# A change to a kernel

A Trainium2 kernel in raw Bass. Each change is traced through the code before it is run; then its result is given, and at the end why.

## The inputs

From the reference program:

~~~python
D_MODEL = 1024
BATCH = 1
SEQ = 1024
DEPTH = 1
MIX_WIDTH = D_MODEL
ATT_WIDTH = MIX_WIDTH // 2
SGU_WIDTH = MIX_WIDTH - ATT_WIDTH
DIFF_HEADS = 4
DIFF_HEAD_DIM = ATT_WIDTH // DIFF_HEADS // 2
DIFF_VALUE_DIM = 2 * DIFF_HEAD_DIM
ROPE_DIM = DIFF_HEAD_DIM // 4
ROPE_THETA = 500000.0
QBLOCK = 128
SGU_GROUPS = 4
SGU_GROUP_WIDTH = SGU_WIDTH // SGU_GROUPS
CHUNK = 128
Q_COLS = DIFF_HEADS * 2 * DIFF_HEAD_DIM
K_COLS = DIFF_HEADS * 2 * DIFF_HEAD_DIM
V_COLS = DIFF_HEADS * DIFF_VALUE_DIM
IN_COLS = Q_COLS + K_COLS + V_COLS + 2 * SGU_WIDTH
N_GROUPS = 4
EXPERTS_PER_GROUP = 8
N_EXPERTS = N_GROUPS * EXPERTS_PER_GROUP
TOP_K_IN_GROUP = 2
D_FF_EXPERT = D_MODEL // 2
RMS_EPS = 1e-6
NEG_INF = -1e30
kernel_name = "hymba_diffattn_sgu_hmoe_layer"
~~~

The reference program's inputs, by name, type and shape:

~~~text
x: float32 [1, 1024, 1024]
positions: int32 [1, 1024]
norm_mix_g: float32 [1, 1024]
w_in: float32 [1, 1024, 2560]
q_norm_g: float32 [1, 64]
k_norm_g: float32 [1, 64]
lambda_q1: float32 [1, 64]
lambda_k1: float32 [1, 64]
lambda_q2: float32 [1, 64]
lambda_k2: float32 [1, 64]
diff_out_norm_g: float32 [1, 128]
sgu_ln_g: float32 [1, 512]
sgu_ln_b: float32 [1, 512]
sgu_w: float32 [1, 4, 128, 128]
sgu_b: float32 [1, 4, 128]
sgu_out_norm_g: float32 [1, 4, 128]
w_out: float32 [1, 1024, 1024]
norm_ffn_g: float32 [1, 1024]
router_group_w: float32 [1, 1024, 4]
router_group_b: float32 [1, 4]
router_expert_w: float32 [1, 1024, 32]
router_expert_b: float32 [1, 32]
expert_w_gate: float32 [1, 32, 1024, 512]
expert_w_up: float32 [1, 32, 1024, 512]
expert_w_down: float32 [1, 32, 512, 1024]
~~~

## The kernel

This version passes the check below. Parts that the changes do not touch are left out, as marked.

~~~python
from contextlib import ExitStack
import numpy as np
import concourse.bass as bass
from concourse import mybir
ALU = mybir.AluOpType
ACT = mybir.ActivationFunctionType
AX = mybir.AxisListType
F32 = mybir.dt.float32
F32R = mybir.dt.float32r
BF16 = mybir.dt.bfloat16
I32 = mybir.dt.int32
P = 128
BANK = 512
KB = 1024
D = 1024
SEQ = 1024
T = SEQ // P
KD = D // P
H = 4
DH = 64
QK = 2 * H
ROPE = DH // 4
HALF = ROPE // 2
THETA = 500000.0
G = 4
WB = 512
NB_IN, NB_OUT = 5, 2
EPS = 1e-6
LAMBDA_INIT = 0.2
NEG = -1e30
NG, EG = 4, 8
NE = NG * EG
F = 512
OVER = 2 * SEQ // P - 1
NT = NE + OVER + 2
NTHR = SEQ // P - 1
EMPTY = 1 << 20
SV, SU, Q, K, V = range(5)
COLUMN = {Q: 0, K: 1, V: 2, SU: 3, SV: 4}
STEPS_IN = NB_IN * KD
STEPS = STEPS_IN + NB_OUT * KD
CHUNKS = 6
AHEAD = 5
CHUNK = 3 * D * F // CHUNKS // P
PROBS = 4
RAW, RING = 8, 4
def build(nc, x, positions, norm_mix_g, w_in, q_norm_g, k_norm_g, lambda_q1, lambda_k1, lambda_q2,
          lambda_k2, diff_out_norm_g, sgu_ln_g, sgu_ln_b, sgu_w, sgu_b, sgu_out_norm_g, w_out,
# ... lines 49 to 51 left out
    with ctx:
        hn2_dram = nc.dram_tensor("hn2_rows", [SEQ, D], F32).ap()
        y_dram = nc.dram_tensor("expert_rows", [2 * SEQ, D], F32).ap()
        table_dram = nc.dram_tensor("slot_table", [P * NT, 2], I32).ap()
        base = -(-nc.sbuf_base // 64) * 64
        A = base + 31 * KB
        B = A + 64 * KB
        C = B + 80 * KB
        at_const = [base]
        def place(name, shape, dt, offset):
            return nc.alloc_sbuf_tensor_at(name, shape, dt, offset=offset)
        def const(name, shape, dt):
            size = int(np.prod(shape[1:])) * (2 if dt == BF16 else 4)
            t = place(name, shape, dt, at_const[0])
            at_const[0] += -(-size // 32) * 32
            assert at_const[0] <= A, name
            return t
        ident = const("ident", [P, P], F32)
        identb = const("identb", [P, P], BF16)
        causal = const("causal", [P, P], BF16)
        earlier = const("earlier", [P, P], BF16)
        onesb = const("onesb", [P, P], BF16)
        gmix = const("gmix", [P, D], F32)
        gffn = const("gffn", [P, D], F32)
        lng = const("lng", [P, WB], F32)
        lnb = const("lnb", [P, WB], F32)
        gsgu = const("gsgu", [P, WB], F32)
        gatt = const("gatt", [P, P], F32)
# ... lines 80 to 85 left out
        router = const("router", [P, KD, NG + NE], F32)
        rbias = const("rbias", [P, NG + NE], F32)
# ... lines 88 to 99 left out
        half = const("half", [P, QK], F32)
        sums = const("sums", [P, 2, QK], F32)
        inv = const("inv", [P, 2, QK], F32)
        sq = const("sq", [P, 2, WB], F32)
        rp = const("rp", [P, 4, QK, HALF], F32)
        nmax = const("nmax", [P, 2 * H * T], F32)
        lsum = const("lsum", [P, H * T, 2], F32)
# ... lines 107 to 111 left out
        kT = place("kT", [P, H, SEQ], F32, A + 16 * KB)
        att = place("att", [P, T, WB], F32, A + 32 * KB)
        h = place("h", [P, T, D], F32, A)
        hn2 = place("hn2", [P, 2, D], F32, A + 48 * KB)
        sq2 = place("sq2", [P, D], F32, A + 56 * KB)
        hnT2 = place("hnT2", [P, KD, P], F32, A + 32 * KB)
        actT_hi = place("actT_hi", [P, F // P, P], F32R, A + 36 * KB)
        actT_lo = place("actT_lo", [P, F // P, P], F32R, A + 52 * KB)
        q = place("q", [P, T, WB], F32, B)
# ... lines 121 to 123 left out
        su = place("su", [P, T, WB], F32, B + 64 * KB)
# ... lines 125 to 127 left out
        wsm = place("wsm", [P, G, P], F32, B + 32 * KB)
        prob = place("prob", [P, PROBS, 2, SEQ], F32, B)
        probT = place("probT", [P, 2, T, P], F32, B + 48 * KB)
        mix_hi = place("mix_hi", [P, KD, SEQ], F32R, B)
        mix_lo = place("mix_lo", [P, KD, SEQ], F32R, B + 32 * KB)
        w_raw = place("w_raw", [P, RAW, WB], F32, C)
        w_hi = place("w_hi", [P, RING, WB], F32R, C + 16 * KB)
        w_lo = place("w_lo", [P, RING, WB], F32R, C + 24 * KB)
        ew_raw = place("ew_raw", [P, CHUNKS, CHUNK], F32, B)
        ew_lo = place("ew_lo", [P, CHUNKS, CHUNK], F32R, B)
        ew_hi = place("ew_hi", [P, CHUNKS, CHUNK], F32R, B + CHUNKS * CHUNK * 4)
        xg = place("xg", [P, D], F32, C + 16 * KB)
# ... lines 140 to 145 left out
        R = A + 38 * KB
        at_r = [R]
        def scratch(name, shape, dt=F32):
            size = int(np.prod(shape[1:])) * (2 if dt == BF16 else 4)
            t = place(name, shape, dt, at_r[0])
            at_r[0] += -(-size // 32) * 32
            assert at_r[0] <= A + 48 * KB, name
            return t
        lg = scratch("lg", [P, T, NG + NE])
        r8 = {n: scratch(n, [P, T]) for n in ("gmax", "gsum", "pgrp", "grank", "m1", "r1", "m2", "r2", "dm", "e2",
                                                "den", "gate1", "gate2", "slot1", "slot2")}
        gd = scratch("gd", [P, T, NG])
# ... lines 158 to 189 left out
        PS = [ctx.enter_context(nc.psum_tensor(f"ps{i}", [P, 2 * BANK], F32)) for i in range(4)]
        def bank(i):
            return PS[i // 2][:, BANK * (i % 2):BANK * (i % 2) + BANK]
        def sem(name):
            return ctx.enter_context(nc.semaphore(name))
        gmix_in, small_in, hx_in = sem("gmix_in"), sem("small_in"), sem("hx_in")
        x_in = [sem(f"x_in{i}") for i in range(4)]
        w_in_sem = [sem(f"w_in{i}") for i in range(RAW)]
        dve_step, pool_step = sem("dve_step"), sem("pool_step")
# ... lines 199 to 203 left out
        w_hi_done, w_lo_done, w_used, acc_ready, acc_out = (
            sem(n) for n in ("w_hi_done", "w_lo_done", "w_used", "acc_ready", "acc_out"))
# ... lines 206 to 210 left out
        s_ready, max_done, exp_done, a_ready, a_turned, aT_done, o_ready, o_done = (
            sem(n) for n in ("s_ready", "max_done", "exp_done", "a_ready", "a_turned", "aT_done", "o_ready", "o_done"))
        att_done = sem("att_done")
        mix_turned, mix_hi_done, mix_lo_done = sem("mix_turned"), sem("mix_hi_done"), sem("mix_lo_done")
        h_ready, ss2_ready, hn2_ready = sem("h_ready"), sem("ss2_ready"), sem("hn2_ready")
        hn2_out = [sem("hn2_out0"), sem("hn2_out1")]
        h_turned, hT_done, logits, lg_done = sem("h_turned"), sem("hT_done"), sem("logits"), sem("lg_done")
        gd_ready, gexp_done, dm_ready, e2_done, cnt_ready, counted, slots_ready = (
# ... lines 219 to 222 left out
        ew_hi_done, ew_lo_done = sem("ew_hi_done"), sem("ew_lo_done")
# ... lines 224 to 230 left out
        x_t = x[0].rearrange("(t p) d -> t p d", p=P)
        out_t = out[0].rearrange("(t p) d -> t p d", p=P)
        y_t = y_dram.rearrange("(c t p) d -> t p c d", p=P, t=T)
        w_cols = [COLUMN[j] for j in range(NB_IN)]
        def w_slice(s):
            if s < STEPS_IN:
                c = w_cols[s // KD]
                return w_in[0, (s % KD) * P:(s % KD + 1) * P, c * WB:(c + 1) * WB]
            s -= STEPS_IN
            return w_out[0, (s % KD) * P:(s % KD + 1) * P, s // KD * WB:(s // KD + 1) * WB]
        def expert_chunk(e, c):
            w = (expert_w_gate, expert_w_up, expert_w_down)[c // 2]
            rows = w.shape[2] // 2
            return w[0, bass.ds(e, 1), (c % 2) * rows:(c % 2 + 1) * rows, :].rearrange("o (k p) n -> p (o k) n", p=P)
        def by_row(ew, c):
            return ew[:, c, :].rearrange("p (k n) -> p k n", n=F if c < 4 else D)
        SMALL = [(lng[:, :], sgu_ln_g.broadcast_to([P, WB])), (lnb[:, :], sgu_ln_b.broadcast_to([P, WB])),
# ... lines 248 to 260 left out
        def done_groups(u):
            return sum(-(-(w // H + 1) // 4) for w in range(u + 1))
        block = ctx.enter_context(nc.Block())
        @block.sync
        def _(sp):
# ... lines 266 to 270 left out
            for s in range(STEPS):
                if s == RAW:
                    for dst, src in SMALL:
                        sp.dma_start(dst, src, allow_slow_non_contiguous=True).then_inc(small_in, 16)
                if s >= RAW:
                    sp.wait_ge(w_lo_done, s - RAW + 1)
                sp.dma_start(w_raw[:, s % RAW, :], w_slice(s)).then_inc(w_in_sem[s % RAW], 16)
                if s == STEPS - 1 - RING:
                    sp.wait_ge(mix_turned, 1)
                    sp.dma_start(h[:, :, :], x[0].rearrange("(t p) d -> p t d", p=P)).then_inc(hx_in, 16)
            sp.wait_ge(w_used, STEPS)
            for c in range(CHUNKS):
                sp.dma_start(by_row(ew_raw, c), expert_chunk(0, c)).then_inc(ew_in[c], 16)
            with sp.Fori(0, NE - 1) as i:
                for c in range(CHUNKS):
                    sp.wait_ge(chunk_used, CHUNKS * i + c + 1)
                    sp.dma_start(by_row(ew_raw, c), expert_chunk(i + 1, c)).then_inc(ew_in[c], 16)
            sp.wait_ge(eid_ready, 2)
            with sp.Fori(0, OVER) as o:
                e = sp.value_load(eidi[0:1, 0, bass.ds(o, 1)], min_val=0, max_val=NE)
# ... lines 291 to 303 left out
        def _(pool):
            steps = [0]
            def link(ins):
                steps[0] += 1
                ins.then_inc(pool_step, 1)
                pool.wait_ge(pool_step, steps[0])
# ... lines 310 to 323 left out
            def rstd(dst, src, n):
                link(pool.tensor_scalar(dst, src, 1.0 / n, EPS, ALU.mult, ALU.add))
                return pool.tensor_tensor(dst, dst, half[:, 0:dst.shape[1]], ALU.pow)
# ... lines 327 to 369 left out
            def squares(i):
                m, t = normed[i]
                if m is su:
                    pool.wait_ge(sg_gated, 2 * G if t >= T // 2 else G)
                else:
                    pool.wait_ge(o_done, H * (t + 1))
                pool.tensor_tensor(sq[:, i % 2, :], m[:, t, :], m[:, t, :], ALU.mult).then_inc(sq_done, 1)
# ... lines 377 to 391 left out
            for t in range(T):
                pool.wait_ge(ss2_ready, t + 1)
                rstd(rs2[:, t:t + 1], ss2[:, t:t + 1], D).then_inc(rs2_ready, 1)
            pool.wait_ge(w_used, STEPS)
            pool.memset(init[:, :], EMPTY).then_inc(init_ready, 1)
            pool.wait_ge(init_ready, 1)
            pool.dma_start(table_dram.rearrange("(p a) c -> p (a c)", p=P), init[:, :]).then_inc(table_init, 16)
# ... lines 399 to 436 left out
            def tile(n):
                pool.wait_ge(rows_turned, n + 1)
                pool.tensor_copy(idx2[:, :], slots[:, bass.ds(n - 1, 1), 1]).then_inc(idx2_set, 1)
                fetch_rows(n + 1, idx1_set, n)
                pool.wait_ge(slots_in, 16)
                pool.wait_ge(ya_done, n)
                pool.wait_ge(yb_done, n)
                pool.wait_ge(idx2_set, n)
                pool.indirect_dma_start(
                    out=y_dram, out_offset=bass.IndirectOffsetOnAxis(ap=idx2[:, 0:1], axis=0),
                    in_=y[:, :], in_offset=None,
                    bounds_check=last_row, oob_is_err=False).then_inc(y_out, 16)
                pool.wait_ge(rows_in, 16 * n + 32)
                pool.wait_ge(y_out, 16 * n)
# ... lines 451 to 464 left out
        def _(act):
            def copy(dst, src):
                return nc.scalar.activation(dst, src, ACT.Copy)
            def square_x(t):
                act.wait_ge(x_in[t % 4], 16 * (t // 4 + 1))
                if t:
                    act.wait_ge(ss_ready, t)
                nc.scalar.activation(sq1[:, :], xin[:, t % 4, :], ACT.Square,
                                     accum_out=ss[:, t:t + 1]).then_inc(ss_ready, 1)
            def split_w(s):
                act.wait_ge(w_in_sem[s % RAW], 16 * (s // RAW + 1))
                if s >= RING:
                    act.wait_ge(w_used, s - RING + 1)
                copy(w_hi[:, s % RING, :], w_raw[:, s % RAW, :]).then_inc(w_hi_done, 1)
# ... lines 479 to 492 left out
            def evacuate(j):
                for t in range(T):
                    if t < T - 1:
                        act.wait_ge(acc_ready, (T - 1) * j + t + 1)
                    else:
                        act.wait_ge(w_used, KD * (j + 1))
                    dst = {SV: sv, SU: su, Q: q, K: k, V: v}[j]
                    nc.scalar.activation(dst[:, t, :], bank(t), ACT.Gelu if j in (SV, SU) else ACT.Copy)\
                        .then_inc(acc_out, 1)
            for s in range(STEPS_IN):
                if s % KD == KD - 1:
                    evacuate(s // KD)
                split_w(s + RING)
            for t in range(T):
                act.wait_ge(qk_turned, 2 * t + 1)
                copy(qT[:, :, P * t:P * t + P], bank(6).rearrange("p (h n) -> p h n", n=P)).then_inc(qT_done, 1)
            def exponentials(u, m):
                n = u // H + 1
                act.wait_ge(max_done, 2 * u + m + 1)
                if u >= PROBS:
                    act.wait_ge(a_turned, done_groups(u - PROBS))
                nc.scalar.activation(prob[:, u % PROBS, m, 0:P * n], PS[(2 * u + m) % 3][:, 0:P * n], ACT.Exp,
                                     bias=nmax[:, 2 * u + m:2 * u + m + 1],
                                     accum_out=lsum[:, u, m:m + 1]).then_inc(exp_done, 1)
            def turned_out(u, group):
                w = min(4, u // H + 1 - 4 * group)
                act.wait_ge(a_turned, done_groups(u - 1) + group + 1)
                if u >= 2:
                    act.wait_ge(o_ready, u - 1)
                copy(probT[:, u % 2, 4 * group:4 * group + w, :],
                     bank(6)[:, 0:P * w].rearrange("p (k n) -> p k n", n=P)).then_inc(aT_done, 1)
            exponentials(0, 0)
            exponentials(0, 1)
            for u in range(H * T):
                if u + 1 < H * T:
# ... lines 528 to 530 left out
                    exponentials(u + 1, 1)
                if u >= H * T // 2:
                    turned_out(u, 1)
            for t in range(T):
                act.wait_ge(mix_turned, t + 1)
                copy(mix_hi[:, :, P * t:P * t + P], PS[t % 2][:, :].rearrange("p (k n) -> p k n", n=P))\
                    .then_inc(mix_hi_done, 1)
            for s in range(STEPS_IN + RING, STEPS):
                split_w(s)
            for t in range(T):
                act.wait_ge(h_ready, T + t + 1)
                if t:
                    act.wait_ge(ss2_ready, t)
                nc.scalar.activation(sq2[:, :], h[:, t, :], ACT.Square,
                                     accum_out=ss2[:, t:t + 1]).then_inc(ss2_ready, 1)
            for t in range(T):
                act.wait_ge(hn2_ready, t + 1)
                act.dma_start(hn2_dram[P * t:P * t + P, :], hn2[:, t % 2, :]).then_inc(hn2_out[t % 2], 16)
                act.wait_ge(h_turned, t + 1)
                if t:
                    act.wait_ge(logits, t)
                copy(hnT2[:, :, :], PS[t % 2][:, :].rearrange("p (k n) -> p k n", n=P)).then_inc(hT_done, 1)
            act.wait_ge(gd_ready, 1)
            nc.scalar.activation(gexp[:, :, :], gd[:, :, :], ACT.Exp).then_inc(gexp_done, 1)
            act.wait_ge(dm_ready, 1)
            nc.scalar.activation(r8["e2"][:, :], r8["dm"][:, :], ACT.Exp).then_inc(e2_done, 1)
            def split_chunks(i, chunks):
                for c in chunks:
                    act.wait_ge(ew_in[c], 16 * i + 16)
                    copy(ew_hi[:, c, :], ew_raw[:, c, :]).then_inc(ew_hi_done, 1)
            def turn_rows(i):
                act.wait_ge(rows_turned, i + 1)
                copy(xT_hi[:, :, :], PS[1][:, :].rearrange("p (k n) -> p k n", n=P)).then_inc(xT_hi_done, 1)
            def tile(i, ahead):
                act.wait_ge(chunk_used, CHUNKS * i + 2)
                nc.scalar.activation(gact[:, :], bank(0), ACT.Silu).then_inc(silu_done, 1)
                split_chunks(i, range(AHEAD, CHUNKS))
                act.wait_ge(hid_turned, i + 1)
                copy(actT_hi[:, :, :], bank(4).rearrange("p (k n) -> p k n", n=P)).then_inc(actT_hi_done, 1)
                turn_rows(i + 1)
                if ahead:
                    split_chunks(i + 1, range(AHEAD - 1))
                act.wait_ge(chunk_used, CHUNKS * i + CHUNKS)
                act.wait_ge(idx2_set, i + 1)
                copy(y[:, 0:BANK], bank(6)).then_inc(ya_done, 1)
                if ahead:
                    split_chunks(i + 1, range(AHEAD - 1, AHEAD))
            act.wait_ge(w_used, STEPS)
            split_chunks(0, range(AHEAD))
            turn_rows(0)
            with act.Fori(0, NE - 1) as i:
# ... lines 582 to 590 left out
        def _(dve):
            steps = [0]
            def link(ins):
                steps[0] += 1
                ins.then_inc(dve_step, 1)
                dve.wait_ge(dve_step, steps[0])
            def residual(j):
                dve.wait_ge(hx_in, 16)
                for t in range(T):
                    if t < T - 1:
                        dve.wait_ge(acc_ready, (T - 1) * (NB_IN + j) + t + 1)
                    else:
                        dve.wait_ge(w_used, STEPS_IN + KD * (j + 1))
                    dst = h[:, t, WB * j:WB * j + WB]
                    dve.tensor_tensor(dst, bank(t), dst, ALU.add).then_inc(h_ready, 1)
            def take_logits(t):
                dve.wait_ge(logits, t + 1)
                dve.tensor_tensor(lg[:, t, :], bank(4 + t % 2)[:, 0:NG + NE], rbias[:, :], ALU.add).then_inc(lg_done, 1)
            dve.wait_ge(gmix_in, 16)
            def scale_x(t):
                dve.wait_ge(rs_ready, t + 1)
                if t >= 2:
                    dve.wait_ge(x_turned, t - 1)
                dve.scalar_tensor_tensor(out=xs[:, t % 2, :], in0=xin[:, t % 4, :], scalar=rs[:, t:t + 1],
                                         in1=gmix[:, :], op0=ALU.mult, op1=ALU.mult).then_inc(xs_ready, 1)
            def lower(dst, turned, hi, t):
                return dve.tensor_tensor(dst[:, :, P * t:P * t + P],
                                         turned.rearrange("p (k n) -> p k n", n=P),
                                         hi[:, :, P * t:P * t + P].bitcast(F32), ALU.subtract)
# ... lines 620 to 625 left out
            def split_w(s):
                dve.wait_ge(w_hi_done, s + 1)
                dve.tensor_tensor(w_lo[:, s % RING, :], w_raw[:, s % RAW, :], w_hi[:, s % RING, :].bitcast(F32),
                                  ALU.subtract).then_inc(w_lo_done, 1)
# ... lines 630 to 637 left out
            ROUND = 1.5 * 2.0 ** 23
# ... lines 639 to 645 left out
            LIM = 3.1415925
# ... lines 647 to 658 left out
            def layer_norm(t):
                dve.wait_ge(acc_out, T * SV + t + 1)
                if t:
                    dve.wait_ge(mv_ready, t)
                link(dve.bn_stats(stat[:, :], sv[:, t, :]))
                dve.bn_aggr(mv[:, t, :], stat[:, :]).then_inc(mv_ready, 1)
            def sum_squares(i):
                dve.wait_ge(sq_done, i + 1)
                dve.reduce_sum(sums[:, i % 2, 0:H], sq[:, i % 2, :].rearrange("p (g d) -> p g d", d=P),
                               AX.X).then_inc(sums_done, 1)
            def item(n):
                return (q, k)[n // T][:, n % T, :].rearrange("p (g d) -> p g d", d=DH)
# ... lines 671 to 679 left out
            def scale(n):
                dve.wait_ge(inv_done, n + 1)
                link(dve.tensor_tensor(item(n), item(n), inv[:, n % 2, :].unsqueeze(2).broadcast_to([P, QK, DH]),
                                       ALU.mult))
                dve.tensor_tensor(item(n), item(n), (gq, gk)[n // T][:, :].unsqueeze(1).broadcast_to([P, QK, DH]),
                                  ALU.mult).then_inc(scaled, 1)
            dve.wait_ge(consts_done, 2)
            for s in range(STEPS_IN):
                j, t = s // KD, s % KD
                split_w(s + RING)
                if j == SV + 1:
                    layer_norm(t)
                if j > Q:
# ... lines 693 to 708 left out
            def maximum(u, m):
                n = u // H + 1
                dve.wait_ge(s_ready, 2 * u + m + 1)
                dve.tensor_reduce(nmax[:, 2 * u + m:2 * u + m + 1], PS[(2 * u + m) % 3][:, 0:P * n], AX.X, ALU.max,
                                  negate=True).then_inc(max_done, 1)
            def combine(u):
# ... lines 715 to 719 left out
                dve.scalar_tensor_tensor(out=prob[:, u % PROBS, 0, 0:P * n], in0=prob[:, u % PROBS, 1, 0:P * n],
                                         scalar=mixc[:, u:u + 1], in1=prob[:, u % PROBS, 0, 0:P * n],
                                         op0=ALU.mult, op1=ALU.add).then_inc(a_ready, 1)
            def head_out(u):
                t, hd = u // H, u % H
                dve.wait_ge(o_ready, u + 1)
                dve.tensor_scalar(att[:, t, P * hd:P * hd + P], bank(7)[:, 0:P], linv[:, u, 0:1], None, ALU.mult)\
                    .then_inc(o_done, 1)
            maximum(0, 0)
            maximum(0, 1)
            maximum(1, 0)
            for u in range(H * T):
# ... lines 732 to 737 left out
                    head_out(u - 2)
                if H <= u < H + T:
                    sum_squares(u - H)
                if u % H == 3 and u > 3 * H:
                    sum_squares(T + u // H - 3)
            head_out(H * T - 2)
            head_out(H * T - 1)
            for i in range(3, 0, -1):
                sum_squares(2 * T - i)
            for t in range(T):
                dve.wait_ge(mix_hi_done, t + 1)
                lower(mix_lo, PS[t % 2][:, :], mix_hi, t).then_inc(mix_lo_done, 1)
            for s in range(STEPS_IN + RING, STEPS):
                if s - RING == STEPS_IN + KD - 1:
                    residual(0)
                split_w(s)
            residual(1)
            for t in range(T):
                dve.wait_ge(rs2_ready, t + 1)
                if t >= 2:
                    dve.wait_ge(hn2_out[t % 2], 16 * (t // 2))
                    dve.wait_ge(h_turned, t - 1)
                dve.scalar_tensor_tensor(out=hn2[:, t % 2, :], in0=h[:, t, :], scalar=rs2[:, t:t + 1],
                                         in1=gffn[:, :], op0=ALU.mult, op1=ALU.mult).then_inc(hn2_ready, 1)
                if t:
                    take_logits(t - 1)
            take_logits(T - 1)
            dve.wait_ge(lg_done, T)
            dve.wait_ge(rtab, 8)
            R8 = {n: m[:, :] for n, m in r8.items()}
            def over(m, shape):
                return m.unsqueeze(2).broadcast_to(shape)
# ... lines 770 to 839 left out
            def split_chunks(i, chunks):
                for c in chunks:
                    dve.wait_ge(ew_hi_done, CHUNKS * i + c + 1)
                    dve.tensor_tensor(ew_lo[:, c, :], ew_raw[:, c, :], ew_hi[:, c, :].bitcast(F32), ALU.subtract)\
                        .then_inc(ew_lo_done, 1)
            def turn_rows(i):
                dve.wait_ge(xT_hi_done, i + 1)
                dve.tensor_tensor(xT_lo[:, :, :], PS[1][:, :].rearrange("p (k n) -> p k n", n=P),
                                  xT_hi[:, :, :].bitcast(F32), ALU.subtract).then_inc(xT_lo_done, 1)
            def tile(i, ahead):
                split_chunks(i, range(AHEAD, CHUNKS))
                dve.wait_ge(chunk_used, CHUNKS * i + 4)
                dve.wait_ge(silu_done, i + 1)
                dve.tensor_tensor(hid[:, :], bank(1), gact[:, :], ALU.mult).then_inc(hid_done, 1)
                dve.wait_ge(actT_hi_done, i + 1)
                dve.tensor_tensor(actT_lo[:, :, :], bank(4).rearrange("p (k n) -> p k n", n=P),
                                  actT_hi[:, :, :].bitcast(F32), ALU.subtract).then_inc(actT_lo_done, 1)
                turn_rows(i + 1)
                if ahead:
                    split_chunks(i + 1, range(AHEAD - 1))
                dve.wait_ge(chunk_used, CHUNKS * i + CHUNKS)
                dve.wait_ge(idx2_set, i + 1)
                dve.tensor_copy(y[:, BANK:], bank(7)).then_inc(yb_done, 1)
                if ahead:
                    split_chunks(i + 1, range(AHEAD - 1, AHEAD))
# ... lines 865 to 882 left out
        def _(pe):
            pe.wait_ge(made, 5)
            def turn(dst, src, n=KD):
                for b in range(n):
                    ins = pe.transpose(dst[:, P * b:P * b + P], src[:, P * b:P * b + P], ident[:, :])
                return ins
# ... lines 889 to 898 left out
            def project(s, hi, lo):
                j, kk = s // KD, s % KD
                pe.wait_ge(w_lo_done, s + 1)
                for t in range(T):
                    if kk == 0 and j and j != NB_IN:
                        if j < NB_IN:
                            pe.wait_ge(acc_out, T * (j - 1) + t + 1)
                        else:
                            pe.wait_ge(h_ready, t + 1)
                    if s == 0 and t == 7:
                        pe.wait_ge(ws_out, 1)
                    rows = slice(P * t, P * t + P)
                    w = w_hi[:, s % RING, :]
                    pe.matmul(bank(t), lo[:, kk, rows], w, start=(kk == 0), stop=False)
                    pe.matmul(bank(t), hi[:, kk, rows], w_lo[:, s % RING, :], start=False, stop=False)
                    ins = pe.matmul(bank(t), hi[:, kk, rows], w, start=False, stop=(kk == KD - 1))
                    if kk == KD - 1 and t < T - 1:
                        ins.then_inc(acc_ready, 1)
                ins.then_inc(w_used, 1)
            for s in range(STEPS_IN):
                project(s, hn_hi, hn_lo)
            pe.wait_ge(sv_done, T)
            for i in range(2 * G):
# ... lines 922 to 952 left out
            def turn_weights(u, group):
                pe.wait_ge(a_ready, u + 1)
                before = done_groups(u - 1) + group
                if before:
                    pe.wait_ge(aT_done, before)
                turn(bank(6), prob[:, u % PROBS, 0, BANK * group:], min(4, u // H + 1 - 4 * group))\
                    .then_inc(a_turned, 1)
            def values(u):
                n, hd = u // H + 1, u % H
                if u:
                    pe.wait_ge(o_done, u)
                pe.wait_ge(aT_done, done_groups(u))
                for b in range(n):
                    ins = pe.matmul(bank(7)[:, 0:P], probT[:, u % 2, b, :], v[:, b, P * hd:P * hd + P],
                                    start=(b == 0), stop=(b == n - 1))
                ins.then_inc(o_ready, 1)
# ... lines 969 to 977 left out
                if u:
                    values(u - 1)
            values(H * T - 1)
            for t in range(T):
                pe.wait_ge(att_done, t + 1)
                pe.wait_ge(sg_done, t + 1)
                pe.wait_ge(exp_done, 2 * H * T)
                if t >= 2:
                    pe.wait_ge(mix_lo_done, t - 1)
                turn(PS[t % 2][:, 0:BANK], att[:, t, :], H)
                turn(PS[t % 2][:, BANK:], su[:, t, :], G).then_inc(mix_turned, 1)
            pe.wait_ge(mix_lo_done, T)
            pe.wait_ge(o_done, H * T)
            for s in range(STEPS_IN, STEPS):
                project(s, mix_hi, mix_lo)
            pe.wait_ge(h_ready, 2 * T)
            for t in range(T):
                pe.wait_ge(hn2_ready, t + 1)
                if t >= 2:
                    pe.wait_ge(hT_done, t - 1)
                turn(PS[t % 2][:, :], hn2[:, t % 2, :]).then_inc(h_turned, 1)
                pe.wait_ge(hT_done, t + 1)
                if t >= 2:
                    pe.wait_ge(lg_done, t - 1)
                for b in range(KD):
                    ins = pe.matmul(bank(4 + t % 2)[:, 0:NG + NE], hnT2[:, b, :], router[:, b, :],
                                    start=(b == 0), stop=(b == KD - 1))
                ins.then_inc(logits, 1)
            pe.wait_ge(cnt_ready, 1)
            flat = cnt[:, :, :].rearrange("p t e -> p (t e)")
            pe.matmul(bank(6)[:, 0:T * NE], earlier[:, :], flat, start=True, stop=True)
            pe.matmul(bank(7)[:, 0:T * NE], onesb[:, :], flat, start=True, stop=True).then_inc(counted, 1)
            def turn_rows(i, part):
                if part == 0:
                    pe.wait_ge(rows_in, 16 * i + 16)
                cols = slice(BANK * part, BANK * part + BANK)
                ins = turn(PS[1][:, cols], xg[:, cols], KD // 2)
                if part:
                    ins.then_inc(rows_turned, 1)
            def product(dst, hi, lo, w_hi, w_lo, first, last):
                pe.matmul(dst, hi, w_hi, start=first, stop=False)
                pe.matmul(dst, hi, w_lo, start=False, stop=False)
                return pe.matmul(dst, lo, w_hi, start=False, stop=last)
            def tile(i):
                pe.wait_ge(xT_lo_done, i + 1)
                for side in range(2):
                    for kk in range(KD):
                        c, row = 2 * side + kk // (KD // 2), kk % (KD // 2)
                        if row == 0:
                            pe.wait_ge(ew_lo_done, CHUNKS * i + c + 1)
                        ins = product(bank(side), xT_hi[:, kk, :], xT_lo[:, kk, :], by_row(ew_hi, c)[:, row, :],
                                      by_row(ew_lo, c)[:, row, :], kk == 0, kk == KD - 1)
                        if row == KD // 2 - 1:
                            ins.then_inc(chunk_used, 1)
                turn_rows(i + 1, 0)
                pe.wait_ge(hid_done, i + 1)
                turn(bank(4), hid[:, :], F // P).then_inc(hid_turned, 1)
                turn_rows(i + 1, 1)
                pe.wait_ge(actT_hi_done, i + 1)
                for kk in range(F // P):
                    c, row = 4 + kk // 2, kk % 2
                    if row == 0:
                        pe.wait_ge(ew_lo_done, CHUNKS * i + c + 1)
                    for b in range(2):
                        cols = slice(BANK * b, BANK * b + BANK)
                        for w in (ew_hi, ew_lo):
                            pe.matmul(bank(6 + b), actT_hi[:, kk, :], by_row(w, c)[:, row, cols],
                                      start=(kk == 0 and w is ew_hi), stop=False)
                pe.wait_ge(actT_lo_done, i + 1)
                for kk in range(F // P):
                    for b in range(2):
                        ins = pe.matmul(bank(6 + b), actT_lo[:, kk, :],
                                        by_row(ew_hi, 4 + kk // 2)[:, kk % 2, BANK * b:BANK * b + BANK],
                                        start=False, stop=(kk == F // P - 1))
                    if kk % 2:
                        ins.then_inc(chunk_used, 1)
# ... lines 1054 to 1064 left out
_INS = ["x", "positions", "norm_mix_g", "w_in", "q_norm_g", "k_norm_g", "lambda_q1", "lambda_k1", "lambda_q2",
# ... lines 1066 to 1068 left out
def kernel(**inputs):
# ... lines 1070 to 1075 left out
    for name in _INS:
        a = _np.ascontiguousarray(inputs[name])
        arrays[f"in_{name}"] = a
        args.append(nc.dram_tensor(f"in_{name}", a.shape, _mybir.dt.from_np(a.dtype), kind="ExternalInput").ap())
    args.append(nc.dram_tensor("out_0", (1, SEQ, D), F32, kind="ExternalOutput").ap())
# ... lines 1081 to 1084 left out
~~~

## The check

Each version is built for the chip and then run in the instruction-level simulator with its race detector on. The run must end, and the outputs must be finite and agree with the reference within bounds. A version can fail by a data race, a semaphore race, a deadlock, NaN or inf, wrong values, a read of memory that it has not written, or a refusal by the build. The simulator fills memory that was never written with NaN and refuses most reads of bytes that still belong to an earlier tile.

## Change 1, to the kernel above

~~~diff
--- before.py
+++ after.py
@@ -24,7 +24,7 @@
 THETA = 500000.0
 G = 4
 WB = 512
-NB_IN, NB_OUT = 5, 2
+NB_IN = 5
 EPS = 1e-6
 LAMBDA_INIT = 0.2
 NEG = -1e30
@@ -37,12 +37,11 @@
 EMPTY = 1 << 20
 SV, SU, Q, K, V = range(5)
 COLUMN = {Q: 0, K: 1, V: 2, SU: 3, SV: 4}
-STEPS_IN = NB_IN * KD
-STEPS = STEPS_IN + NB_OUT * KD
+STEPS = NB_IN * KD
 CHUNKS = 6
 AHEAD = 5
 CHUNK = 3 * D * F // CHUNKS // P
-PROBS = 4
+PROBS = 3
 RAW, RING = 8, 4
 def build(nc, x, positions, norm_mix_g, w_in, q_norm_g, k_norm_g, lambda_q1, lambda_k1, lambda_q2,
           lambda_k2, diff_out_norm_g, sgu_ln_g, sgu_ln_b, sgu_w, sgu_b, sgu_out_norm_g, w_out,
@@ -71,8 +70,10 @@
         causal = const("causal", [P, P], BF16)
         earlier = const("earlier", [P, P], BF16)
         onesb = const("onesb", [P, P], BF16)
+        at_gmix = at_const[0]
         gmix = const("gmix", [P, D], F32)
         gffn = const("gffn", [P, D], F32)
+        at_ln = at_const[0]
         lng = const("lng", [P, WB], F32)
         lnb = const("lnb", [P, WB], F32)
         gsgu = const("gsgu", [P, WB], F32)
@@ -100,6 +101,7 @@
         half = const("half", [P, QK], F32)
         sums = const("sums", [P, 2, QK], F32)
         inv = const("inv", [P, 2, QK], F32)
+        at_sq = at_const[0]
         sq = const("sq", [P, 2, WB], F32)
         rp = const("rp", [P, 4, QK, HALF], F32)
         nmax = const("nmax", [P, 2 * H * T], F32)
@@ -112,9 +114,10 @@
         kT = place("kT", [P, H, SEQ], F32, A + 16 * KB)
         att = place("att", [P, T, WB], F32, A + 32 * KB)
         h = place("h", [P, T, D], F32, A)
-        hn2 = place("hn2", [P, 2, D], F32, A + 48 * KB)
-        sq2 = place("sq2", [P, D], F32, A + 56 * KB)
-        hnT2 = place("hnT2", [P, KD, P], F32, A + 32 * KB)
+        hn2 = place("hn2", [P, 2, D], F32, B + 48 * KB)
+        sq2 = place("sq2", [P, D], F32, at_gmix)
+        hnT2 = place("hnT2", [P, KD, P], F32, at_ln)
+        lg = place("lg", [P, T, NG + NE], F32, at_sq)
         actT_hi = place("actT_hi", [P, F // P, P], F32R, A + 36 * KB)
         actT_lo = place("actT_lo", [P, F // P, P], F32R, A + 52 * KB)
         q = place("q", [P, T, WB], F32, B)
@@ -128,11 +131,15 @@
         wsm = place("wsm", [P, G, P], F32, B + 32 * KB)
         prob = place("prob", [P, PROBS, 2, SEQ], F32, B)
         probT = place("probT", [P, 2, T, P], F32, B + 48 * KB)
-        mix_hi = place("mix_hi", [P, KD, SEQ], F32R, B)
-        mix_lo = place("mix_lo", [P, KD, SEQ], F32R, B + 32 * KB)
+        mix_hi = place("mix_hi", [P, 2, KD, P], F32R, B)
+        mix_lo = place("mix_lo", [P, 2, KD, P], F32R, B + 8 * KB)
         w_raw = place("w_raw", [P, RAW, WB], F32, C)
         w_hi = place("w_hi", [P, RING, WB], F32R, C + 16 * KB)
         w_lo = place("w_lo", [P, RING, WB], F32R, C + 24 * KB)
+        wo_raw = place("wo_raw", [P, KD, D], F32, C)
+        wo_lo = place("wo_lo", [P, KD, D], F32R, C)
+        wo_hi = [place(f"wo_hi{kk}", [P, D], F32R, at + 4 * KB * (kk % n)) for kk, (at, n) in
+                 enumerate(4 * [(A + 48 * KB, 4)] + 2 * [(B + 24 * KB, 2)] + 2 * [(B + 56 * KB, 2)])]
         ew_raw = place("ew_raw", [P, CHUNKS, CHUNK], F32, B)
         ew_lo = place("ew_lo", [P, CHUNKS, CHUNK], F32R, B)
         ew_hi = place("ew_hi", [P, CHUNKS, CHUNK], F32R, B + CHUNKS * CHUNK * 4)
@@ -151,7 +158,6 @@
             at_r[0] += -(-size // 32) * 32
             assert at_r[0] <= A + 48 * KB, name
             return t
-        lg = scratch("lg", [P, T, NG + NE])
         r8 = {n: scratch(n, [P, T]) for n in ("gmax", "gsum", "pgrp", "grank", "m1", "r1", "m2", "r2", "dm", "e2",
                                                 "den", "gate1", "gate2", "slot1", "slot2")}
         gd = scratch("gd", [P, T, NG])
@@ -192,7 +198,8 @@
             return PS[i // 2][:, BANK * (i % 2):BANK * (i % 2) + BANK]
         def sem(name):
             return ctx.enter_context(nc.semaphore(name))
-        gmix_in, small_in, hx_in = sem("gmix_in"), sem("small_in"), sem("hx_in")
+        gmix_in, small_in, wo_in = sem("gmix_in"), sem("small_in"), sem("wo_in")
+        hx_in = [sem(f"hx_in{t}") for t in range(T)]
         x_in = [sem(f"x_in{i}") for i in range(4)]
         w_in_sem = [sem(f"w_in{i}") for i in range(RAW)]
         dve_step, pool_step = sem("dve_step"), sem("pool_step")
@@ -212,6 +219,7 @@
             sem(n) for n in ("s_ready", "max_done", "exp_done", "a_ready", "a_turned", "aT_done", "o_ready", "o_done"))
         att_done = sem("att_done")
         mix_turned, mix_hi_done, mix_lo_done = sem("mix_turned"), sem("mix_hi_done"), sem("mix_lo_done")
+        wo_hi_done, wo_lo_done, mixed = sem("wo_hi_done"), sem("wo_lo_done"), sem("mixed")
         h_ready, ss2_ready, hn2_ready = sem("h_ready"), sem("ss2_ready"), sem("hn2_ready")
         hn2_out = [sem("hn2_out0"), sem("hn2_out1")]
         h_turned, hT_done, logits, lg_done = sem("h_turned"), sem("hT_done"), sem("logits"), sem("lg_done")
@@ -233,11 +241,8 @@
         y_t = y_dram.rearrange("(c t p) d -> t p c d", p=P, t=T)
         w_cols = [COLUMN[j] for j in range(NB_IN)]
         def w_slice(s):
-            if s < STEPS_IN:
-                c = w_cols[s // KD]
-                return w_in[0, (s % KD) * P:(s % KD + 1) * P, c * WB:(c + 1) * WB]
-            s -= STEPS_IN
-            return w_out[0, (s % KD) * P:(s % KD + 1) * P, s // KD * WB:(s // KD + 1) * WB]
+            c = w_cols[s // KD]
+            return w_in[0, (s % KD) * P:(s % KD + 1) * P, c * WB:(c + 1) * WB]
         def expert_chunk(e, c):
             w = (expert_w_gate, expert_w_up, expert_w_down)[c // 2]
             rows = w.shape[2] // 2
@@ -275,10 +280,12 @@
                 if s >= RAW:
                     sp.wait_ge(w_lo_done, s - RAW + 1)
                 sp.dma_start(w_raw[:, s % RAW, :], w_slice(s)).then_inc(w_in_sem[s % RAW], 16)
-                if s == STEPS - 1 - RING:
-                    sp.wait_ge(mix_turned, 1)
-                    sp.dma_start(h[:, :, :], x[0].rearrange("(t p) d -> p t d", p=P)).then_inc(hx_in, 16)
             sp.wait_ge(w_used, STEPS)
+            sp.dma_start(wo_raw[:, :, :], w_out[0].rearrange("(k p) n -> p k n", p=P)).then_inc(wo_in, 16)
+            sp.wait_ge(s_ready, 2 * H * T)
+            for t in range(T):
+                sp.dma_start(h[:, t, :], x_t[t]).then_inc(hx_in[t], 16)
+            sp.wait_ge(mixed, 2 * T)
             for c in range(CHUNKS):
                 sp.dma_start(by_row(ew_raw, c), expert_chunk(0, c)).then_inc(ew_in[c], 16)
             with sp.Fori(0, NE - 1) as i:
@@ -392,7 +399,7 @@
             for t in range(T):
                 pool.wait_ge(ss2_ready, t + 1)
                 rstd(rs2[:, t:t + 1], ss2[:, t:t + 1], D).then_inc(rs2_ready, 1)
-            pool.wait_ge(w_used, STEPS)
+            pool.wait_ge(mixed, 2 * T)
             pool.memset(init[:, :], EMPTY).then_inc(init_ready, 1)
             pool.wait_ge(init_ready, 1)
             pool.dma_start(table_dram.rearrange("(p a) c -> p (a c)", p=P), init[:, :]).then_inc(table_init, 16)
@@ -499,10 +506,11 @@
                     dst = {SV: sv, SU: su, Q: q, K: k, V: v}[j]
                     nc.scalar.activation(dst[:, t, :], bank(t), ACT.Gelu if j in (SV, SU) else ACT.Copy)\
                         .then_inc(acc_out, 1)
-            for s in range(STEPS_IN):
+            for s in range(STEPS):
                 if s % KD == KD - 1:
                     evacuate(s // KD)
-                split_w(s + RING)
+                if s + RING < STEPS:
+                    split_w(s + RING)
             for t in range(T):
                 act.wait_ge(qk_turned, 2 * t + 1)
                 copy(qT[:, :, P * t:P * t + P], bank(6).rearrange("p (h n) -> p h n", n=P)).then_inc(qT_done, 1)
@@ -521,6 +529,7 @@
                     act.wait_ge(o_ready, u - 1)
                 copy(probT[:, u % 2, 4 * group:4 * group + w, :],
                      bank(6)[:, 0:P * w].rearrange("p (k n) -> p k n", n=P)).then_inc(aT_done, 1)
+            act.wait_ge(wo_in, 16)
             exponentials(0, 0)
             exponentials(0, 1)
             for u in range(H * T):
@@ -531,25 +540,33 @@
                     exponentials(u + 1, 1)
                 if u >= H * T // 2:
                     turned_out(u, 1)
-            for t in range(T):
+                if 2 * H <= u < 2 * H + KD:
+                    copy(wo_hi[u - 2 * H][:, :], wo_raw[:, u - 2 * H, :]).then_inc(wo_hi_done, 1)
+            def upper_mixed(t):
                 act.wait_ge(mix_turned, t + 1)
-                copy(mix_hi[:, :, P * t:P * t + P], PS[t % 2][:, :].rearrange("p (k n) -> p k n", n=P))\
+                copy(mix_hi[:, t % 2, :, :], PS[0][:, :].rearrange("p (k n) -> p k n", n=P))\
                     .then_inc(mix_hi_done, 1)
-            for s in range(STEPS_IN + RING, STEPS):
-                split_w(s)
-            for t in range(T):
-                act.wait_ge(h_ready, T + t + 1)
+            def second_norm(t):
+                act.wait_ge(h_ready, 2 * t + 2)
                 if t:
                     act.wait_ge(ss2_ready, t)
                 nc.scalar.activation(sq2[:, :], h[:, t, :], ACT.Square,
                                      accum_out=ss2[:, t:t + 1]).then_inc(ss2_ready, 1)
-            for t in range(T):
+            def norm_out(t):
                 act.wait_ge(hn2_ready, t + 1)
                 act.dma_start(hn2_dram[P * t:P * t + P, :], hn2[:, t % 2, :]).then_inc(hn2_out[t % 2], 16)
                 act.wait_ge(h_turned, t + 1)
                 if t:
                     act.wait_ge(logits, t)
-                copy(hnT2[:, :, :], PS[t % 2][:, :].rearrange("p (k n) -> p k n", n=P)).then_inc(hT_done, 1)
+                copy(hnT2[:, :, :], PS[1][:, :].rearrange("p (k n) -> p k n", n=P)).then_inc(hT_done, 1)
+            upper_mixed(0)
+            for t in range(T + 1):
+                if t:
+                    second_norm(t - 1)
+                if t + 1 < T:
+                    upper_mixed(t + 1)
+                if t:
+                    norm_out(t - 1)
             act.wait_ge(gd_ready, 1)
             nc.scalar.activation(gexp[:, :, :], gd[:, :, :], ACT.Exp).then_inc(gexp_done, 1)
             act.wait_ge(dm_ready, 1)
@@ -575,7 +592,7 @@
                 copy(y[:, 0:BANK], bank(6)).then_inc(ya_done, 1)
                 if ahead:
                     split_chunks(i + 1, range(AHEAD - 1, AHEAD))
-            act.wait_ge(w_used, STEPS)
+            act.wait_ge(mixed, 2 * T)
             split_chunks(0, range(AHEAD))
             turn_rows(0)
             with act.Fori(0, NE - 1) as i:
@@ -594,18 +611,15 @@
                 steps[0] += 1
                 ins.then_inc(dve_step, 1)
                 dve.wait_ge(dve_step, steps[0])
-            def residual(j):
-                dve.wait_ge(hx_in, 16)
-                for t in range(T):
-                    if t < T - 1:
-                        dve.wait_ge(acc_ready, (T - 1) * (NB_IN + j) + t + 1)
-                    else:
-                        dve.wait_ge(w_used, STEPS_IN + KD * (j + 1))
-                    dst = h[:, t, WB * j:WB * j + WB]
-                    dve.tensor_tensor(dst, bank(t), dst, ALU.add).then_inc(h_ready, 1)
+            def residual(t, b):
+                if b == 0:
+                    dve.wait_ge(hx_in[t], 16)
+                dve.wait_ge(mixed, 2 * t + b + 1)
+                dst = h[:, t, BANK * b:BANK * b + BANK]
+                dve.tensor_tensor(dst, bank(4 + b), dst, ALU.add).then_inc(h_ready, 1)
             def take_logits(t):
                 dve.wait_ge(logits, t + 1)
-                dve.tensor_tensor(lg[:, t, :], bank(4 + t % 2)[:, 0:NG + NE], rbias[:, :], ALU.add).then_inc(lg_done, 1)
+                dve.tensor_tensor(lg[:, t, :], bank(6 + t % 2)[:, 0:NG + NE], rbias[:, :], ALU.add).then_inc(lg_done, 1)
             dve.wait_ge(gmix_in, 16)
             def scale_x(t):
                 dve.wait_ge(rs_ready, t + 1)
@@ -684,9 +698,10 @@
                 dve.tensor_tensor(item(n), item(n), (gq, gk)[n // T][:, :].unsqueeze(1).broadcast_to([P, QK, DH]),
                                   ALU.mult).then_inc(scaled, 1)
             dve.wait_ge(consts_done, 2)
-            for s in range(STEPS_IN):
+            for s in range(STEPS):
                 j, t = s // KD, s % KD
-                split_w(s + RING)
+                if s + RING < STEPS:
+                    split_w(s + RING)
                 if j == SV + 1:
                     layer_norm(t)
                 if j > Q:
@@ -725,6 +740,7 @@
                 dve.wait_ge(o_ready, u + 1)
                 dve.tensor_scalar(att[:, t, P * hd:P * hd + P], bank(7)[:, 0:P], linv[:, u, 0:1], None, ALU.mult)\
                     .then_inc(o_done, 1)
+            sum_heads = {max(H * (t + 1) + 3, H + T + t): t for t in range(T - 1)}
             maximum(0, 0)
             maximum(0, 1)
             maximum(1, 0)
@@ -738,29 +754,39 @@
                     head_out(u - 2)
                 if H <= u < H + T:
                     sum_squares(u - H)
-                if u % H == 3 and u > 3 * H:
-                    sum_squares(T + u // H - 3)
+                if 2 * H <= u < 2 * H + KD:
+                    kk = u - 2 * H
+                    dve.wait_ge(wo_hi_done, kk + 1)
+                    dve.tensor_tensor(wo_lo[:, kk, :], wo_raw[:, kk, :], wo_hi[kk][:, :].bitcast(F32), ALU.subtract)\
+                        .then_inc(wo_lo_done, 1)
+                if u in sum_heads:
+                    sum_squares(T + sum_heads[u])
             head_out(H * T - 2)
             head_out(H * T - 1)
-            for i in range(3, 0, -1):
-                sum_squares(2 * T - i)
-            for t in range(T):
+            sum_squares(2 * T - 1)
+            def lower_mixed(t):
                 dve.wait_ge(mix_hi_done, t + 1)
-                lower(mix_lo, PS[t % 2][:, :], mix_hi, t).then_inc(mix_lo_done, 1)
-            for s in range(STEPS_IN + RING, STEPS):
-                if s - RING == STEPS_IN + KD - 1:
-                    residual(0)
-                split_w(s)
-            residual(1)
-            for t in range(T):
+                dve.tensor_tensor(mix_lo[:, t % 2, :, :], PS[0][:, :].rearrange("p (k n) -> p k n", n=P),
+                                  mix_hi[:, t % 2, :, :].bitcast(F32), ALU.subtract).then_inc(mix_lo_done, 1)
+            def second_norm(t):
                 dve.wait_ge(rs2_ready, t + 1)
                 if t >= 2:
                     dve.wait_ge(hn2_out[t % 2], 16 * (t // 2))
                     dve.wait_ge(h_turned, t - 1)
                 dve.scalar_tensor_tensor(out=hn2[:, t % 2, :], in0=h[:, t, :], scalar=rs2[:, t:t + 1],
                                          in1=gffn[:, :], op0=ALU.mult, op1=ALU.mult).then_inc(hn2_ready, 1)
-                if t:
-                    take_logits(t - 1)
+            lower_mixed(0)
+            for t in range(T + 1):
+                if t:
+                    residual(t - 1, 1)
+                if t + 1 < T:
+                    lower_mixed(t + 1)
+                if t:
+                    second_norm(t - 1)
+                if t < T:
+                    residual(t, 0)
+                if t >= 2:
+                    take_logits(t - 2)
             take_logits(T - 1)
             dve.wait_ge(lg_done, T)
             dve.wait_ge(rtab, 8)
@@ -900,11 +926,8 @@
                 j, kk = s // KD, s % KD
                 pe.wait_ge(w_lo_done, s + 1)
                 for t in range(T):
-                    if kk == 0 and j and j != NB_IN:
-                        if j < NB_IN:
-                            pe.wait_ge(acc_out, T * (j - 1) + t + 1)
-                        else:
-                            pe.wait_ge(h_ready, t + 1)
+                    if kk == 0 and j:
+                        pe.wait_ge(acc_out, T * (j - 1) + t + 1)
                     if s == 0 and t == 7:
                         pe.wait_ge(ws_out, 1)
                     rows = slice(P * t, P * t + P)
@@ -915,7 +938,7 @@
                     if kk == KD - 1 and t < T - 1:
                         ins.then_inc(acc_ready, 1)
                 ins.then_inc(w_used, 1)
-            for s in range(STEPS_IN):
+            for s in range(STEPS):
                 project(s, hn_hi, hn_lo)
             pe.wait_ge(sv_done, T)
             for i in range(2 * G):
@@ -978,31 +1001,54 @@
                 if u:
                     values(u - 1)
             values(H * T - 1)
-            for t in range(T):
+            def product(dst, hi, lo, w_hi, w_lo, first, last):
+                pe.matmul(dst, hi, w_hi, start=first, stop=False)
+                pe.matmul(dst, hi, w_lo, start=False, stop=False)
+                return pe.matmul(dst, lo, w_hi, start=False, stop=last)
+            def turn_mixed(t):
                 pe.wait_ge(att_done, t + 1)
                 pe.wait_ge(sg_done, t + 1)
-                pe.wait_ge(exp_done, 2 * H * T)
-                if t >= 2:
-                    pe.wait_ge(mix_lo_done, t - 1)
-                turn(PS[t % 2][:, 0:BANK], att[:, t, :], H)
-                turn(PS[t % 2][:, BANK:], su[:, t, :], G).then_inc(mix_turned, 1)
-            pe.wait_ge(mix_lo_done, T)
-            pe.wait_ge(o_done, H * T)
-            for s in range(STEPS_IN, STEPS):
-                project(s, mix_hi, mix_lo)
-            pe.wait_ge(h_ready, 2 * T)
-            for t in range(T):
+                if t:
+                    pe.wait_ge(mix_lo_done, t)
+                turn(PS[0][:, 0:BANK], att[:, t, :], H)
+                turn(PS[0][:, BANK:], su[:, t, :], G).then_inc(mix_turned, 1)
+            def project_out(t, b):
+                pe.wait_ge(mix_lo_done, t + 1)
+                if t:
+                    pe.wait_ge(h_ready, 2 * t - 1 + b)
+                cols = slice(BANK * b, BANK * b + BANK)
+                for kk in range(KD):
+                    ins = product(bank(4 + b), mix_hi[:, t % 2, kk, :], mix_lo[:, t % 2, kk, :], wo_hi[kk][:, cols],
+                                  wo_lo[:, kk, cols], kk == 0, kk == KD - 1)
+                ins.then_inc(mixed, 1)
+            def turn_normed(t):
                 pe.wait_ge(hn2_ready, t + 1)
-                if t >= 2:
-                    pe.wait_ge(hT_done, t - 1)
-                turn(PS[t % 2][:, :], hn2[:, t % 2, :]).then_inc(h_turned, 1)
+                if t:
+                    pe.wait_ge(hT_done, t)
+                turn(PS[1][:, :], hn2[:, t % 2, :]).then_inc(h_turned, 1)
+            def router_logits(t):
                 pe.wait_ge(hT_done, t + 1)
                 if t >= 2:
                     pe.wait_ge(lg_done, t - 1)
                 for b in range(KD):
-                    ins = pe.matmul(bank(4 + t % 2)[:, 0:NG + NE], hnT2[:, b, :], router[:, b, :],
+                    ins = pe.matmul(bank(6 + t % 2)[:, 0:NG + NE], hnT2[:, b, :], router[:, b, :],
                                     start=(b == 0), stop=(b == KD - 1))
                 ins.then_inc(logits, 1)
+            pe.wait_ge(exp_done, 2 * H * T)
+            pe.wait_ge(o_done, H * T)
+            pe.wait_ge(wo_lo_done, KD)
+            turn_mixed(0)
+            for t in range(T + 1):
+                if t + 1 < T:
+                    turn_mixed(t + 1)
+                if t < T:
+                    project_out(t, 0)
+                if t:
+                    turn_normed(t - 1)
+                if t < T:
+                    project_out(t, 1)
+                if t:
+                    router_logits(t - 1)
             pe.wait_ge(cnt_ready, 1)
             flat = cnt[:, :, :].rearrange("p t e -> p (t e)")
             pe.matmul(bank(6)[:, 0:T * NE], earlier[:, :], flat, start=True, stop=True)
@@ -1014,10 +1060,6 @@
                 ins = turn(PS[1][:, cols], xg[:, cols], KD // 2)
                 if part:
                     ins.then_inc(rows_turned, 1)
-            def product(dst, hi, lo, w_hi, w_lo, first, last):
-                pe.matmul(dst, hi, w_hi, start=first, stop=False)
-                pe.matmul(dst, hi, w_lo, start=False, stop=False)
-                return pe.matmul(dst, lo, w_hi, start=False, stop=last)
             def tile(i):
                 pe.wait_ge(xT_lo_done, i + 1)
                 for side in range(2):
~~~

### Trace

1. Hunks in order.
 - Constants: `NB_OUT` and `STEPS_IN` go, `STEPS` = 40, `PROBS` 4→3.
 - Placement: `sq2` over `gmix`, `hnT2` over `lng`/`lnb`, `lg` over `sq`, `hn2` to B+48 KB. `mix_hi`/`mix_lo` become two-slot, `wo_raw`/`wo_lo` go to C, eight `wo_hi` are added.
 - Semaphores: `wo_in`, `hx_in[t]`, `wo_hi_done`, `wo_lo_done`, `mixed`.
 - SP: one `w_out` load, eight `h` loads, expert loads behind `mixed` = 16.
 - Pool: init waits for `mixed`.
 - ACT: splits `wo_hi` inside attention, then a per-tile pipeline; expert splits wait for `mixed`.
 - DVE: `wo_lo`, earlier `sum_heads`, per-tile residual, norm and logits.
 - PE: per-tile turns on PS[0]/PS[1], products on banks 4/5, logits on banks 6/7.

2. Projection tail. `if s + RING < STEPS` stops both splits at s = 39, so 40 slices are split and `project` runs 40 times. `w_used` reaches 40, which SP awaits before writing `wo_raw`. Each slice's matmuls wait on `w_lo_done`, so the readers of w_raw, w_hi and w_lo are finished. 8·1024·4 = 32 KB covers exactly those rings.

3. `wo_hi` addresses: kk 0–3 at A+48..64, kk 4,5 at B+24..32, kk 6,7 at B+56..64. `prob` is now 3·2·4 = 24 KB, ending at B+24; `probT` is B+48..56. No printed attention buffer overlaps them. The placements of k, v and sv are left out; former `prob` slot 3 already lay at B+24..32 and was first written at u = 3, earlier than the new write at u = 12. What B+56..64 held stays unseen.

4. Does `wo_lo` overwrite `wo_raw` too early? ACT copies slice kk, increments `wo_hi_done`, and DVE waits `kk + 1` before its in-place subtract. Both engines write F32R outputs for the F32R matmuls. PE waits `wo_lo_done, KD`. Closed.

5. With three prob slots, ACT reuses slot u%3 after `a_turned, done_groups(u - PROBS)`, which uses the constant. The turn of u−3 has by then finished reading both the combined slot and, earlier, its second half.

6. `sum_heads` keys: t=0→12, 1→13, 2→15, 3→19, 4→23, 5→27, 6→31; all distinct. Squares of head tile t need `o_done` 4(t+1). At u = 12 `head_out(10)` has run, count 11 ≥ 4; at u = 31 `head_out(29)`, count 30 ≥ 28. The remaining one is index 15. Order 0..15 is kept. norm_sums is partly left out; the order of its own reads is not guessed.

7. Mix ring. ACT writes `mix_hi[:, t % 2]` after `mix_turned` t+1. PE issues `turn_mixed(t)` after `project_out(t-2, 1)`, and the Trainium skill's TensorE page states that matmuls start and complete in program order, so slot readers are finished. PS[0] reuse waits `mix_lo_done, t`; DVE itself followed `mix_hi_done`. Both consumers are covered.

8. Banks. `project_out(t,b)` waits `h_ready` 2t−1+b; DVE produces (t−1,b) as increment 2(t−1)+b+1 = 2t−1+b. At t=7,b=1 that is 14, tile 6's second half. Banks 0–5 are freed by `exp_done` 64, bank 7 by `o_done` 32, bank 6 by the `aT_done` wait inside `values(31)`. Logits banks alternate behind `lg_done, t - 1`. No two engines meet on a bank.

9. Deadlock? Iteration 1: PE turns mix 2 after `mix_lo_done` 2, projects (1,0), waits `hn2_ready` 1. DVE takes `residual(0,1)`, `lower_mixed(2)`, which needs ACT's `upper_mixed(2)`; ACT precedes that with `second_norm(0)` on `h_ready` 2, already possible. Then Pool gives `rs2_ready`, DVE gives hn2, PE turns it, ACT's `norm_out(0)` supplies `hT_done`. A middle trip, 4, repeats this with `hn2_out` 16·(t//2) from DMAs issued two tiles back. At t=8 no new mix or residual (t,0) occurs. Logits 0–6 are taken in the loop and 7 after it. It advances.

10. Aliases. `hnT2` is 4096 bytes = lng + lnb; `lg` is 8·36·4 = 1152 bytes in sq's 4096. `lg` is first written after all `sum_squares` on DVE, and after `rs2_ready`, which Pool issues after its norm code. `h` overlaps kT; SP waits `s_ready` 64, the last score matmul. Where ss2 and rs2 live is in left-out lines.

11. Is the new `hn2` place free of the expert buffers? `ew_hi` starts at B + 6·2048·4 = B+48 KB, chunk 0 spanning B+48..56: exactly both `hn2` slots. Formerly `hn2` was at A+48..56, away from `ew_hi`.

12. Readers of the last `hn2` tiles are DVE's writer-side successors, PE, and ACT's DMA `hn2_dram[...] <- hn2[:, t % 2, :]`. PE is closed by ACT's `h_turned, t + 1`. For the DMA, DVE waits `hn2_out[t % 2], 16 * (t // 2)`: at t=6, 48 on hn2_out0 (tiles 0,2,4); at t=7, 48 on hn2_out1 (tiles 1,3,5). Nothing there covers tiles 6 and 7, whose completion means 64 on each.

13. Does ACT learn of completion before `copy(ew_hi[:, 0, :], ew_raw[:, 0, :])`? Its waits are gd_ready, dm_ready, `mixed` 16, and `ew_in[0]` 16. SP's chunk 0 load waits only `mixed`, which precedes even the last hn2. Issuing the DMA from ACT does not help: the Trainium skill's DMA page says data has landed only when the full semaphore count arrives, and sequence on an engine is no substitute.

14. An indirect route: gd_ready and dm_ready follow DVE, which waits `rtab, 8`. Pool must wait on `hn2_out` before gathering rows, in fetch_rows or near it, but those gathers need slots that DVE computes after the routing tables, so they come after ACT's release. The lines behind rtab are partly left out; no printed line ties ACT or dm_ready to count 64.

15. Weighing: the arithmetic, banks and pipeline close. What remains is ACT's write of `ew_hi` chunk 0 against unfinished DMA reads of `hn2` for tiles 6 and 7. The overlap is certain, and the ordering is missing from every printed line. Routing time may usually hide it, but a race detector should report it as a data race. The left-out routing lines are the main uncertainty.

Verdict before the run: it fails with a data race (chance of passing: 27 in 100).

### Result

The version failed with a data race.

~~~text
RaceCondition: Single-core race (core 0)
WRITE(ew_hi_129) without proper synchronization with prior op READ(hn2_95) that updates hn2_out0 to 64, but this WRITE only waited on hn2_out0 >= 48. The prior op is SDMA packets on HWDGE queue of Activation (qActDynamicHW) engines 0,1,2,3,4,5,6,7,8,9,10,11,12,13,14,15 (#6 on engine 0).
Prior Instruction I-1892 : ACT DMACopy wait:S[hn2_ready]>=7 out=[dt.float32@hn2_rows_set+786432:[[1024, 128], [1, 1024]]] in=[dt.float32@hn2_95_set:[[2048, 128], [1, 1024]]] queue=qActDynamicHW mode=Copy oob_is_err=True cce_op=AluOpType.bypass single_packet=False ant_dge_precooked=True  update:S[hn2_out0]+=16
Current Instruction I-1910 : ACT Activation wait:S[ew_in0]>=16 out=[dt.float32r@ew_hi_129_set:[[12288, 128], [1, 2048]]] in=[dt.float32@ew_raw_127_set:[[12288, 128], [1, 2048]], 0, 1, 0] func=ActivationFunctionType.Copy  update:S[ew_hi_done]++1
~~~

## Trying a fix

Steps 11 to 13 found this fault. `WRITE(ew_hi_129)` (I-1910) is chunk 0 at B + 48 KB. The prior I-1892 waited `hn2_ready` 7 and reads tile 6. Only 48 of 64 on `hn2_out0` were awaited; `hn2_out1` lacks tile 7. ACT must await both at 64 before its first expert split.

~~~diff
--- before.py
+++ after.py
@@ -594,4 +594,6 @@
                     split_chunks(i + 1, range(AHEAD - 1, AHEAD))
             act.wait_ge(mixed, 2 * T)
+            for m in hn2_out:
+                act.wait_ge(m, 16 * (T // 2))
             split_chunks(0, range(AHEAD))
             turn_rows(0)
~~~

Each semaphore receives four increments of 16, so 64 covers all the DMAs out of its `hn2` slot. ACT issued all eight before these waits, and none depends on a later ACT instruction, so no deadlock is added. Every later write of `ew_hi` on ACT follows. The remaining risk is a second overlap in the expert phase, at addresses in left-out lines, which this stop could have hidden; the printed overlaps there are ordered by `mixed`. Chance of passing: 86 in 100.

The patched version passed the check.

The run confirms that with both waits the kernel ends without a race or a deadlock in the simulator; the patched version was not run on a chip. The patch cures the fault. It gives up the overlap of the last two `hn2` DMAs with ACT's work behind the waits, the chunk 0 split first. The same waits at the end of ACT's per-tile loop would also do. "Ordered by `mixed`" is not true of `hn2` under `ew_hi`, which `h_turned` and the new waits order.

## Why change 1 failed

The deciding rule: by the Trainium skill's DMA page only the full completion count, not a part of it, says that a DMA is done, and issue from the same engine does not order it with the compute that follows on that engine. Before the change `hn2` lay at `A + 48 * KB`, apart from `ew_hi`, so ACT's copy needed no wait on `hn2_out`.

A chip has the same gap. If the DMA were late, rows of `hn2_rows` would hold expert weights; the routing work in between probably hides this (not run).

The trace in hindsight. The trace's verdict was right, and steps 11 to 13 decided it. The message shows the gap for tile 6 alone; the code gives tile 7 the same one, and the patched version waits for both.

Step 12 is false in "DVE's writer-side successors" as readers of the last `hn2` tiles: the readers are PE's turn and ACT's DMA, while DVE writes them. Step 5 is false in giving the turn a read of the slot's second half: the turn reads `prob[:, u % PROBS, 0, ...]` only, and DVE's `combine` reads the second half before it raises `a_ready`, so the conclusion stands.

Step 14 rested on left-out lines, and the failing run settles its doubt: the indirect route did not bring the full count to ACT's write. Step 3's doubt about what B+56 to B+64 KB held is settled only as far as the simulator, by the patched version's pass.

To carry over. When a change moves a buffer that a DMA reads or writes onto bytes that a later phase writes, check that the later write is ordered, by its own wait or through another engine's, after the full completion count of the last DMA on each of its semaphores, since ring-reuse waits may stop short of the final trips.
